# A change to a kernel

A Trainium2 kernel in raw Bass. Each change is traced through the code before it is run; then its result is given, and at the end why.

## The inputs

From the reference program:

~~~python
D_MODEL = 1024
BATCH = 1
SEQ = 256
DEPTH = 2
N_MIXERS = 2
N_RET_LAYERS = (DEPTH + 1) // 2
N_CONV_LAYERS = DEPTH // 2
RET_HEADS = D_MODEL // 256
RET_QK_DIM = D_MODEL // RET_HEADS
RET_V_DIM = 2 * D_MODEL // RET_HEADS
RET_CHUNK = 128
ROPE_BASE = 10000.0
CONV_WIDTH = 31
FF_DIM = 7 * D_MODEL // 2
N_EXPERTS = 8
TOP_K = 2
EPS = 1e-6
kernel_name = "hybrid_retention_conformer_moe"
_drawn_inputs = setup_inputs
def setup_inputs(seed: int = 0) -> dict:
    key = jax.random.key(seed)
    ks = jax.random.split(key, 20)
    f32 = jnp.float32
    D, F, E = D_MODEL, FF_DIM, N_EXPERTS
    ret_in = 2 * RET_HEADS * RET_QK_DIM + 2 * RET_HEADS * RET_V_DIM
    ret_v = RET_HEADS * RET_V_DIM
    def nrm(k, shape, fan_in):
        return jax.random.normal(k, shape, f32) * (fan_in ** -0.5)
    def gain(k, shape):
        return 1.0 + 0.02 * jax.random.normal(k, shape, f32)
    def bias(k, shape):
        return 0.02 * jax.random.normal(k, shape, f32)
    return {
        "x": jax.random.normal(ks[0], (BATCH, SEQ, D), f32),
        "positions": jnp.broadcast_to(jnp.arange(SEQ, dtype=jnp.int32)[None, :], (BATCH, SEQ)),
        "norm_mix_g": gain(ks[1], (DEPTH, D)),
        "norm_ffn_g": gain(ks[2], (DEPTH, D)),
        "final_norm_g": gain(ks[3], (D,)),
        "ret_w_in": nrm(ks[4], (N_RET_LAYERS, D, ret_in), D),
        "ret_w_out": nrm(ks[5], (N_RET_LAYERS, ret_v, D), ret_v),
        "conv_w_pw1": nrm(ks[6], (N_CONV_LAYERS, D, 2 * D), D),
        "conv_b_pw1": bias(ks[7], (N_CONV_LAYERS, 2 * D)),
        "conv_w_dw": nrm(ks[8], (N_CONV_LAYERS, CONV_WIDTH, D), CONV_WIDTH),
        "conv_b_dw": bias(ks[9], (N_CONV_LAYERS, D)),
        "conv_ln_g": gain(ks[10], (N_CONV_LAYERS, D)),
        "conv_ln_b": bias(ks[11], (N_CONV_LAYERS, D)),
        "conv_w_pw2": nrm(ks[12], (N_CONV_LAYERS, D, D), D),
        "conv_b_pw2": bias(ks[13], (N_CONV_LAYERS, D)),
        "ffn_w_gu": nrm(ks[14], (N_RET_LAYERS, D, 2 * F), D),
        "ffn_w_down": nrm(ks[15], (N_RET_LAYERS, F, D), F),
        "moe_w_router": nrm(ks[16], (N_CONV_LAYERS, D, E), D),
        "moe_w_gu": nrm(ks[17], (N_CONV_LAYERS, E, D, 2 * F), D),
        "moe_w_down": nrm(ks[18], (N_CONV_LAYERS, E, F, D), F),
    }
def setup_inputs(seed=0):
    import zlib
    import numpy as np
    out = dict(_drawn_inputs(seed))
    spreads = {}
    factors = {'final_norm_g': 9.07,
     'conv_b_pw1': 3.942,
     'conv_ln_g': 2.844,
     'conv_ln_b': 6.661,
     'conv_b_pw2': 4.827}
    for name, (base, spread) in spreads.items():
        noise = np.random.default_rng([zlib.crc32(name.encode()), seed]).standard_normal(out[name].shape)
        drawn = base * np.exp(spread * noise) if base else spread * noise
        out[name] = __import__('jax').numpy.asarray(drawn.astype(out[name].dtype))
    for name, factor in factors.items():
        out[name] = (out[name] * factor).astype(out[name].dtype)
    return out
~~~

## The kernel

This version passes the check below. Parts that the changes do not touch are left out, as marked.

~~~python
import numpy as np
import concourse.bass as bass
from concourse import mybir
from contextlib import ExitStack
SEQ, D, P = 256, 1024, 128
TILES = SEQ // P
HEADS, DQK, DV = 4, 256, 512
FF, NE = 3584, 8
TAPS = 31
EPS = 1e-6
BANK = 512
DC = D // P
RAW, SPLIT = 6, 3
BLK = 2048
STEPS = FF // BANK
STEP_BLOCKS = 6
# ... lines 17 to 20 left out
B_MOE = B_PW2 + 4
# ... lines 22 to 24 left out
MOE_BLOCKS = STEPS * STEP_BLOCKS
# ... lines 26 to 28 left out
SOLO, MAINS, SIDE = 3, 4, 7
B_MAIN = B_MOE + SOLO * MOE_BLOCKS
S_MAIN = STEPS + SOLO * STEPS
MIXED = 8
ROUND = STEPS + 2
def trunk(nc, x, positions, norm_mix_g, norm_ffn_g, final_norm_g, ret_w_in, ret_w_out, conv_w_pw1,
# ... lines 35 to 39 left out
    with ctx:
        ctx.enter_context(nc.allow_non_contiguous_dma(reason="small vectors"))
        cursor = [(nc.sbuf_base + 63) // 64 * 64]
        def at(name, shape, dt, where=None):
            size = int(np.prod(shape[1:])) * 4
            off = cursor[0] if where is None else where
            if where is None:
                cursor[0] += (size + 63) // 64 * 64
            assert off + size <= nc.sbuf_usable_end, (name, off + size)
            return nc.alloc_sbuf_tensor_at(name, shape, dt, offset=off)
# ... lines 50 to 52 left out
        res = at("res", [P, TILES, D], f32)
# ... lines 54 to 87 left out
        S = at("S", [P, 2, 384], f32, r_at + 8192)
# ... lines 89 to 102 left out
        conv_at = stage_at + 16384
# ... lines 104 to 110 left out
        warm = at("warm", [P, 2], f32, conv_at + 16384 + 9152 + 12288)
        diag = at("diag", [P, 8, P], f32, stage_at + 8192)
        zh = at("zh", [P, TILES, D], f32r, conv_at)
        zl = at("zl", [P, TILES, D], f32r, conv_at + 8192)
        hT32 = at("hT32", [P, DC, SEQ], f32, conv_at + 16384)
        m_at = conv_at + 24576
        yh = at("yh", [P, 2, D], f32r, m_at)
        yl = at("yl", [P, 2, D], f32r, m_at + 8192)
        onehot = at("onehot", [P, TILES, 2 * P], f32r, m_at + 16384)
        onehotT = at("onehotT", [P, 2, SEQ], f32r, m_at + 18432)
# ... lines 121 to 131 left out
        comb = at("comb", [P, TILES, NE + 1], f32, m_at + 23232)
# ... lines 133 to 136 left out
        z_rows = nc.dram_tensor("z_rows", (SEQ + 1, D), f32, kind="Internal").ap()
        table = nc.dram_tensor("slot_table", (2 * NE * P, 1), f32, kind="Internal").ap()
        by_slot = table.rearrange("(p n) o -> p (n o)", p=P)
        xg = at("xg", [P, 4, D], f32, conv_at)
# ... lines 141 to 145 left out
        both = at("both", [P, TILES], f32, m_at + 21760)
        cell = at("cell", [P, 2, TILES], f32, m_at + 21824)
        second = at("second", [P, 2, TILES], f32, m_at + 21888)
        address = at("address", [P, 2, TILES], i32, m_at + 21952)
# ... lines 150 to 155 stand in the diff
        side_hid = at("side_hid", [P, TILES, BANK], f32, conv_at + 4096)
        side_hT = at("side_hT", [P, 4, TILES, 2 * P], f32r, conv_at + 8192)
        side_onehot = at("side_onehot", [P, TILES, 2 * P], f32r, gains_at + 4096)
        side_onehotT = at("side_onehotT", [P, 2, SEQ], f32r, gains_at + 6144)
        X = [xx[:, :, 0, :], xx[:, :, 1, :], xb0, xb1]
        bank = [ctx.enter_context(nc.psum_tensor(f"bank{i}", [P, BANK], f32)) for i in range(8)]
        def sem(name):
            return ctx.enter_context(nc.semaphore(name))
# ... lines 164 to 166 left out
        pe_done = sem("pe_done")
# ... lines 168 to 196 left out
        res_done = sem("res_done")
# ... lines 198 to 255 left out
        gate1_out = sem("gate1_out")
        gate1_ps = sem("gate1_ps")
        onehot0_done = sem("onehot0_done")
        wr_done = sem("wr_done")
# ... lines 260 to 265 stand in the diff
        side_ohT_ps = sem("side_ohT_ps")
        side_ohT_done = sem("side_ohT_done")
        side_gather_ps = sem("side_gather_ps")
        side_silu_done = sem("side_silu_done")
# ... lines 270 to 280 left out
        yh_done = sem("yh_done")
        yl_done = sem("yl_done")
        scat_ps = sem("scat_ps")
# ... lines 284 to 289 left out
        DOWN = [[bank[4], bank[5]], [bank[6], bank[7]]]
        PE_TAPS = [(c, k) for c in range(VECTOR_CHUNKS, DC) for k in range(TAPS)]
        def pw1_bank(q):
            return 4 * ((q + 1) % 2)
        def taps_to(chunk):
            return sum(c <= chunk for c, k in PE_TAPS)
# ... lines 296 to 301 stand in the diff
        SIDE_ROWS = [b[:, :].rearrange("p (c t n) -> p c t n", c=2, t=2) for b in SCAT_SIDE]
        def need_of(eng, e):
            return eng.value_load(plan[0:1, 0, bass.ds(e + 1, 1)], min_val=0, max_val=3)
        def need_before(eng, e):
# ... lines 306 to 310 left out
        def _(sp):
            for t in range(TILES):
                sp.dma_start(res[:, t, :], x[0, t * P:(t + 1) * P, :]).then_inc(L[f"x{t}"], 16)
# ... lines 314 to 318 left out
            def cols(w, half, col):
# ... lines 320 to 322 left out
            for n in range(12):
                for half in range(2):
                    load(2 * n + half, cols(ret_w_in[0], half, n * BANK))
# ... lines 326 to 336 left out
            def gu(w, base, s, six=0):
                for half in range(2):
                    load(base + half, cols(w, half, s * BANK), six)
# ... lines 340 to 407 left out
            for t in range(TILES):
                for h in range(2):
                    sp.wait_ge(z_done, 16 + 2 * t + h + 1)
                    cols = slice(h * BANK, (h + 1) * BANK)
                    sp.dma_start(out[0, t * P:(t + 1) * P, cols], z[:, t, cols]).then_inc(out_done, 16)
            sp.wait_ge(out_done, 64)
        @block.gpsimd
        def _(pool):
# ... lines 416 to 432 left out
            nc.gpsimd.memset(onehotT[:, :, :].bitcast(f32), 0.0).then_inc(moe_set, 1)
            nc.gpsimd.memset(comb[:, :, 0:1], 0.0).then_inc(moe_set, 1)
            nc.gpsimd.memset(rk[:, 5, 0, :], 0.0).then_inc(moe_set, 1)
            nc.gpsimd.memset(fill[:, :], float(SEQ)).then_inc(fill_set, 1)
            nc.gpsimd.memset(tot[:, 0:1], 0.0).then_inc(yh_done, 2)
            nc.gpsimd.memset(tot[:, 1:2], 0.0).then_inc(yl_done, 2)
            nc.gpsimd.memset(tot[:, 2:3], 0.0).then_inc(scat_ps, 2)
# ... lines 440 to 443 left out
            def build_onehot(dst, place):
                for h in range(2):
                    for n in range(2 * TILES):
                        at_ = n % 2 * P + h * HALF
                        last = nc.gpsimd.tensor_scalar(dst[:, n // 2, at_:at_ + HALF], iota[:, h * HALF:(h + 1) * HALF],
                                                       slot[:, place, n, h:h + 1], None, ALU.is_equal)
# ... lines 450 to 469 left out
            own(nc.gpsimd.tensor_tensor(flat[1], flat[1], flat[0], ALU.subtract), 1)
# ... lines 471 to 473 left out
            def fetch(buffer, place, tile):
                return nc.gpsimd.indirect_dma_start(
                    out=xg[:, buffer, :], out_offset=None, in_=z_rows,
# ... lines 477 to 482 stand in the diff
                    pool.wait_ge(rows2_in, 16 * min(place - 1, SOLO - 1))
                fetch(0, place, 0).then_inc(rows_in, 16)
                if place < SOLO:
                    fetch(1, place, 1).then_inc(rows2_in, 16)
                build_onehot(onehot, place).then_inc(onehot_done, 1)
                if place == 1:
                    for t in range(2):
                        fetch(2 + t, SIDE, t).then_inc(side_rows_in, 16)
                    build_onehot(side_onehot, SIDE).then_inc(side_onehot_done, 1)
            root(4)
        @block.scalar
        def _(act):
# ... lines 495 to 502 left out
            def squares(k, tiles=range(TILES)):
                for t in tiles:
# ... lines 505 to 507 left out
                    else:
                        act.wait_ge(res_done, 2 * (k - 1 if k < 4 else k - 1 + NE) + t + 1)
                    dst = unread[:, t, :] if k == 1 else unread3[:, t, :] if k == 3 else z[:, t, :]
                    nc.scalar.activation(dst, res[:, t, :], ACT.Square, accum_out=ss[:, t:t + 1]).then_inc(ss_done, 1)
# ... lines 512 to 514 left out
            def hi(base, six=0):
                act.wait_ge(arrived[base % RAW], 16 * transfers(base) + 16 * six)
                if base >= SPLIT:
                    act.wait_ge(pe_done, base - SPLIT + 1 + 6 * six)
                nc.scalar.activation(whi[base % SPLIT][:, :], raw[base % RAW][:, :], ACT.Copy).then_inc(hi_done, 1)
            def xh_evac(k, tiles=range(TILES)):
                for t in tiles:
                    for q in range(2):
                        act.wait_ge(zT_done, 4 * k + 2 * t + q + 1)
                        nc.scalar.activation(xh[:, 4 * q:4 * q + 4, t, :],
                                             bank[2 * t + q][:, :].rearrange("p (c n) -> p c n", c=4),
                                             ACT.Copy).then_inc(xh_done, 1)
# ... lines 527 to 533 left out
            def vg(n):
                act.wait_ge(pe_done, 2 * n + 2)
# ... lines 536 to 541 left out
            for n in range(1, 12):
                hi(2 * n)
                hi(2 * n + 1)
                if n == 1:
                    act.wait_ge(small_ps, 1)
                    nc.scalar.activation(smallT[:, :], bank[4][:, 256:304], ACT.Copy).then_inc(small_sb, 1)
                    nc.scalar.activation(wdwT[:, :], bank[4][:, 0:248], ACT.Copy).then_inc(small_sb, 1)
# ... lines 549 to 556 left out
            for h in range(HEADS):
                act.wait_ge(qkT_done, 2 * h + 1)
                nc.scalar.activation(qT[:, 2 * h:2 * h + 2, :], bank[QKT[2 * h]][:, :].rearrange("p (c n) -> p c n", c=2),
                                     ACT.Copy).then_inc(qTc, 1)
# ... lines 561 to 566 left out
            def oTh_evac(h):
                for t in range(TILES):
                    act.wait_ge(oT_ps, 2 * h + t + 1)
                    nc.scalar.activation(oTh[:, 4 * h:4 * h + 4, t * P:(t + 1) * P],
                                         bank[6 + t][:, :].rearrange("p (c n) -> p c n", c=4), ACT.Copy).then_inc(oTh_done, 1)
# ... lines 572 to 593 left out
            def silu(s, before, tiles, scaled=False):
                act.wait_ge(pe_done, before)
# ... lines 596 to 644 left out
            def gate_sigmoid(q):
                act.wait_ge(pe_done, B_PW1 + 2 * q + 2)
# ... lines 647 to 685 left out
            for t in range(TILES):
                act.wait_ge(lnr_done, 1)
                nc.scalar.activation(diag[:, t, :], ident, ACT.Copy, scale=lnv[:, 1, t:t + 1]).then_inc(lnd_done, 1)
            for c in range(DC):
# ... lines 690 to 692 left out
                nc.scalar.activation(xh[:, c, :, :], y[:, c, :].rearrange("p (t n) -> p t n", t=TILES), ACT.Copy).then_inc(vh_done, 1)
# ... lines 694 to 696 left out
            for t in range(TILES):
# ... lines 698 to 700 left out
                nc.scalar.activation(hT32[:, 0:4, t * P:(t + 1) * P],
                                     bank[2 * t][:, :].rearrange("p (c n) -> p c n", c=4), ACT.Copy).then_inc(hT32_done, 1)
# ... lines 703 to 731 left out
            def y_hi(used):
                act.wait_ge(pe_done, used)
                for n in range(2):
                    nc.scalar.activation(yh[:, 0, n * BANK:(n + 1) * BANK], DOWN[0][n][:, :], ACT.Copy).then_inc(yh_done, 1)
            def y_hi2(used):
                act.wait_ge(pe_done, used)
# ... lines 738 to 763 left out
            def gate_out(s, before):
                act.wait_ge(pe_done, before)
                act.wait_ge(hid_done, 2 * s)
                act.wait_ge(hT_ps, 2 * s)
                nc.scalar.activation(gate_in, bank[0][:, :], ACT.Copy).then_inc(silu_done, 1)
            def up_out(before):
                act.wait_ge(pe_done, before)
                nc.scalar.activation(up_in, bank[2][:, :], ACT.Copy).then_inc(hid_done, 1)
# ... lines 772 to 775 left out
            def hidT_hi(s):
                act.wait_ge(hid_done, 2 * s)
                nc.scalar.activation(hT[:, :, 0, HALF:P], hidT, ACT.Copy).then_inc(hTh_done, 1)
# ... lines 779 to 802 left out
            def side_gates_out(before):
                act.wait_ge(pe_done, before)
                nc.scalar.activation(side_hid[:, 1, :], SIDE_BANKS[1][:, :], ACT.Copy).then_inc(gate1_out, 1)
# ... lines 806 to 858 left out
            def plain_step(s, kind, six):
                base = B_MAIN + 28
                hidden_hi(s, kind)
                for j in range(2, 5):
                    hi(base + j, six)
                gates(s, base + 2 + 6 * six, kind)
                hi(base + 5, six)
                hi(base + 6, six)
                ups(s, base + 4 + 6 * six, kind)
                hi(base + 7, six)
            def side_y_hi():
                act.wait_ge(side_done, 1)
                act.wait_ge(tile1_free, 2 * MAINS)
                for n in range(2):
                    nc.scalar.activation(yh[:, 0, n * BANK:(n + 1) * BANK], SIDE_DOWN[0][n][:, :], ACT.Copy).then_inc(yh_done, 1)
                nc.scalar.activation(yh[:, 1, :], acc[:, :], ACT.Copy).then_inc(side_yh_done, 1)
# ... lines 875 to 883 left out
            def main_onehotT_out(i):
                act.wait_ge(ohT_ps, i + SOLO + 1)
                nc.scalar.activation(onehotT[:, 0, :], bank[3][:, 0:SEQ], ACT.Copy).then_inc(ohT_done, 1)
            xh_gathered(0)
            act.wait_ge(zl_done, 2)
            for t in range(TILES):
                nc.scalar.activation(z[:, t, :], z[:, t, :], ACT.Copy, scale=rstd[:, t:t + 1]).then_inc(zn_done, 1)
# ... lines 891 to 913 left out
            with act.If(need_of(act, SOLO) < 1):
                gate_out(S_MAIN, B_MAIN + 2)
# ... lines 916 to 918 left out
                gate_silu(S_MAIN)
            with act.Else():
                silu(S_MAIN, B_MAIN + 2, 1)
# ... lines 922 to 924 left out
            nc.scalar.activation(onehotT[:, 0, :], bank[5][:, 0:SEQ], ACT.Copy).then_inc(ohT_done, 1)
            act.wait_ge(side_ohT_ps, 1)
            nc.scalar.activation(side_onehotT[:, :, :], bank[4][:, :].rearrange("p (s n) -> p s n", s=2),
                                 ACT.Copy).then_inc(side_ohT_done, 1)
            act.wait_ge(side_gather_ps, 1)
            for q in range(4):
                for t, xb in enumerate((xb0, xb1)):
                    nc.scalar.activation(xb[:, 2 * q:2 * q + 2, 0:P], SIDE_ROWS[q][:, :, t, :],
                                         ACT.Copy).then_inc(side_xh_done, 1)
            with act.Fori(0, MAINS - 1) as i:
# ... lines 935 to 944 left out
                y_hi(B_MAIN + 54 + 6 * six)
# ... lines 946 to 950 left out
                    next_main(i, FULL)
            main_onehotT_out(MAINS - 1)
            with act.If(need_of(act, SOLO + MAINS - 1) < 1):
# ... lines 954 to 960 stand in the diff
            seq = [0]
            def own(ins):
                seq[0] += 1
                ins.then_inc(dve_seq, 1)
                dve.wait_ge(dve_seq, seq[0])
            def lo(base, six=0):
                dve.wait_ge(hi_done, base + 1 + 6 * six)
                nc.vector.tensor_tensor(wlo[base % SPLIT][:, :], raw[base % RAW][:, :],
                                        whi[base % SPLIT][:, :].bitcast(f32), ALU.subtract).then_inc(lo_done, 1)
            def mean_square(k, t):
                dve.wait_ge(ss_done, 2 * k + t + 1)
                nc.vector.tensor_scalar(ms[:, t:t + 1], ss[:, t:t + 1], 1.0 / D, EPS, ALU.mult, ALU.add).then_inc(ms_done, 1)
            def normalise(k, t, halves=(0, 1)):
                dve.wait_ge(L[f"gain{k}"], 16)
                dve.wait_ge(rstd_done, 2 * k + t + 1)
                for h in halves:
                    cols = slice(h * BANK, (h + 1) * BANK)
                    nc.vector.scalar_tensor_tensor(z[:, t, cols], res[:, t, cols], rstd[:, t:t + 1],
                                                   gains[:, k % 2, cols], ALU.mult, ALU.mult).then_inc(z_done, 1)
# ... lines 980 to 985 left out
            def xl_evac(k, tiles=range(TILES)):
                for t in tiles:
                    for q in range(2):
                        dve.wait_ge(xh_done, 4 * k + 2 * t + q + 1)
                        nc.vector.tensor_tensor(xl[:, 4 * q:4 * q + 4, t, :],
                                                bank[2 * t + q][:, :].rearrange("p (c n) -> p c n", c=4),
                                                xh[:, 4 * q:4 * q + 4, t, :].bitcast(f32),
                                                ALU.subtract).then_inc(xl_done, 1)
            def normalise_first(t):
                dve.wait_ge(gain_ps, 1)
                dve.wait_ge(rstd_done, t + 1)
                for h in range(2):
                    cols = slice(h * BANK, (h + 1) * BANK)
                    nc.vector.scalar_tensor_tensor(z[:, t, cols], res[:, t, cols], rstd[:, t:t + 1],
# ... lines 1000 to 1029 left out
            def rope(n):
                dve.wait_ge(pe_done, 2 * n + 2)
# ... lines 1032 to 1066 left out
            def head(h):
# ... lines 1068 to 1076 left out
                for t in range(TILES):
                    m = 2 * h + t
                    nc.vector.scalar_tensor_tensor(o[:, h, t, :], bank[OB[h] + t][:, :], mv[:, m, 0:1], sg[:, h, t, :],
                                                   ALU.subtract, ALU.mult).then_inc(o_free, 1)
            def oTl_evac(h):
                for t in range(TILES):
                    dve.wait_ge(oTh_done, 2 * h + t + 1)
                    nc.vector.tensor_tensor(oTl[:, 4 * h:4 * h + 4, t * P:(t + 1) * P],
                                            bank[6 + t][:, :].rearrange("p (c n) -> p c n", c=4),
                                            oTh[:, 4 * h:4 * h + 4, t * P:(t + 1) * P].bitcast(f32),
                                            ALU.subtract).then_inc(oTl_done, 1)
# ... lines 1088 to 1106 left out
            def residual(n, used, banks=DOWN):
                for t in range(TILES):
                    if t == 0:
                        dve.wait_ge(half_down, n)
                    else:
                        dve.wait_ge(pe_done, used)
                    for h in range(2):
                        cols = slice(h * BANK, (h + 1) * BANK)
                        last = nc.vector.tensor_tensor(res[:, t, cols], banks[t][h][:, :], res[:, t, cols], ALU.add)
                    last.then_inc(res_done, 1)
# ... lines 1117 to 1121 left out
            def add_banks(t, banks):
                for h in range(2):
                    cols = slice(h * BANK, (h + 1) * BANK)
                    last = nc.vector.tensor_tensor(res[:, t, cols], banks[t][h][:, :], res[:, t, cols], ALU.add)
                last.then_inc(res_done, 1)
            def times_gain(k, t):
                dve.wait_ge(L[f"gain{k}"], 16)
                dve.wait_ge(res_done, 2 * k - 1 + t)
                for h in range(2):
                    cols = slice(h * BANK, (h + 1) * BANK)
                    nc.vector.tensor_tensor(z[:, t, cols], res[:, t, cols], gains[:, k % 2, cols], ALU.mult).then_inc(z_done, 1)
# ... lines 1133 to 1136 left out
            dve.wait_ge(pe_done, B_FFN)
# ... lines 1138 to 1143 left out
            def hidden_scaled(s, used):
                dve.wait_ge(pe_done, used)
# ... lines 1146 to 1150 left out
            def hidden(s, used, tiles):
                dve.wait_ge(pe_done, used)
# ... lines 1153 to 1169 left out
            def vl(c):
                dve.wait_ge(vh_done, c + 1)
                nc.vector.tensor_tensor(xl[:, c, :, :], y[:, c, :].rearrange("p (t n) -> p t n", t=TILES),
                                        xh[:, c, :, :].bitcast(f32), ALU.subtract).then_inc(vl_done, 1)
# ... lines 1174 to 1322 left out
            nc.vector.tensor_scalar(planf[:, 3, :], planf[:, 0, :], -float(HALF), HALF - 1.0, ALU.mult,
                                    ALU.add).then_inc(res_done, 2)
# ... lines 1325 to 1328 left out
            for t in range(TILES):
                place = rk[:, 5, t, :]
# ... lines 1331 to 1343 left out
            for t in range(TILES):
                dve.wait_ge(zh_done, t + 1)
                nc.vector.scalar_tensor_tensor(zl[:, t, :], z[:, t, :], rstd[:, t:t + 1], zh[:, t, :].bitcast(f32),
                                               ALU.mult, ALU.subtract).then_inc(zl_done, 1)
# ... lines 1348 to 1354 left out
            def xl_gathered(e, banks=bank):
                for q in range(2):
                    dve.wait_ge(xeh_done, 2 * e + q + 1)
                    nc.vector.tensor_tensor(xl[:, 4 * q:4 * q + 4, 0, :], banks[q][:, :].rearrange("p (c n) -> p c n", c=4),
                                                   xh[:, 4 * q:4 * q + 4, 0, :].bitcast(f32), ALU.subtract).then_inc(xel_done, 1)
# ... lines 1360 to 1378 left out
            def later_slots():
# ... lines 1380 to 1386 left out
                for t in range(TILES):
                    place = sorted4[:, t, 1:NE]
# ... lines 1389 to 1417 left out
            def y_lo(e):
                for n in range(2):
                    dve.wait_ge(yh_done, 2 * e + n + 1)
                    cols = slice(n * BANK, (n + 1) * BANK)
                    nc.vector.tensor_tensor(yl[:, 0, cols], DOWN[0][n][:, :], yh[:, 0, cols].bitcast(f32),
                                            ALU.subtract).then_inc(yl_done, 1)
            def y_lo2(n2):
                dve.wait_ge(y2h_done, n2 + 1)
                for n in range(2):
                    cols = slice(n * BANK, (n + 1) * BANK)
                    last = nc.vector.tensor_tensor(yl[:, 1, cols], DOWN[1][n][:, :], yh[:, 1, cols].bitcast(f32), ALU.subtract)
                last.then_inc(y2l_done, 1)
            def accumulate(e, banks=SCAT, share_at=None, halves=(0, 1)):
                for n in halves:
                    dve.wait_ge(scat_ps, 2 * e + n + 1)
                    for t in range(TILES):
                        cols = slice(n * BANK, (n + 1) * BANK)
                        last = nc.vector.scalar_tensor_tensor(res[:, t, cols], banks[2 * t + n][:, :],
                                                              comb[:, t, bass.ds(e if share_at is None else share_at, 1)],
                                                              res[:, t, cols],
                                                              ALU.mult, ALU.add)
                        if n == 1:
                            last.then_inc(res_done, 1)
                return last
# ... lines 1442 to 1467 left out
            def hidT_lo(s):
                dve.wait_ge(hTh_done, s)
                nc.vector.tensor_tensor(hT[:, :, 0, P:P + HALF], hidT, hT[:, :, 0, HALF:P].bitcast(f32),
                                        ALU.subtract).then_inc(hTl_done, 1)
            def expert_few(e):
                six, done = STEPS * e, STEPS * e + STEPS
                with dve.If(e > 0):
                    y_lo(e)
                    lo(B_MOE + 2, six)
                    lo(B_MOE + 3, six)
                    accumulate(e)
# ... lines 1479 to 1481 left out
                with dve.Fori(0, STEPS - 1) as i:
# ... lines 1483 to 1491 left out
            def hidden_lo(s, kind):
                if kind == FEW:
                    hidT_lo(s)
                else:
                    hTl_evac(s, 1)
            def side_hidden(n, used):
                dve.wait_ge(pe_done, used)
# ... lines 1499 to 1502 left out
            def side_hT_lo(n):
                dve.wait_ge(side_hTh_done, n)
                for t in range(TILES):
                    last = nc.vector.tensor_tensor(side_hT[:, :, t, P:2 * P],
                                                   SIDE_BANKS[t][:, :].rearrange("p (c n) -> p c n", c=4),
# ... lines 1508 to 1513 stand in the diff
                    last = nc.vector.tensor_tensor(acc[:, cols], SIDE_DOWN[1][h][:, :], acc[:, cols], ALU.add)
                last.then_inc(tile1_free, 1)
            def mixed_steps(i, w, kind):
# ... lines 1517 to 1523 stand in the diff
                        lo(b + j, six)
                    if k == 2:
                        side_hT_lo(n)
# ... lines 1527 to 1529 left out
                    lo(b + 6, six)
                    lo(b + 7, six)
                    if kind == FEW:
# ... lines 1533 to 1543 stand in the diff
                    hidden(s, B_MAIN + 58 + 6 * six, 1)
                lo(B_MAIN + 58, six)
# ... lines 1546 to 1554 stand in the diff
                    hidden(s, base + 4 + 6 * six, 1)
# ... lines 1556 to 1562 stand in the diff
                    cols = slice(n * BANK, (n + 1) * BANK)
                    nc.vector.tensor_tensor(yl[:, 0, cols], SIDE_DOWN[0][n][:, :], yh[:, 0, cols].bitcast(f32),
                                            ALU.subtract).then_inc(yl_done, 1)
                dve.wait_ge(side_yh_done, 1)
                nc.vector.tensor_tensor(yl[:, 1, :], acc[:, :], yh[:, 1, :].bitcast(f32), ALU.subtract).then_inc(side_yl_done, 1)
# ... lines 1568 to 1579 stand in the diff
                nc.vector.tensor_scalar(doubled[:, :, 1], sorted4[:, 2, :], P + HALF + 0.5, None, ALU.is_lt)
                nc.vector.tensor_scalar(twice[:, :], iota[:, 0:NE], 2.0, 1.0, ALU.mult, ALU.add)
                nc.vector.reduce_sum(token[:, 2:3], earlier, AX.X)
                own(nc.vector.tensor_scalar(mark[:, :, :], ranks, 0.5, None, ALU.is_gt))
# ... lines 1584 to 1588 left out
                own(nc.vector.tensor_tensor(cell[:, 1, :], both[:, :], cell[:, 0, :], ALU.subtract))
# ... lines 1590 to 1601 left out
            with dve.Fori(0, SOLO) as e:
# ... lines 1603 to 1610 left out
                lo(B_MOE + MOE_BLOCKS, STEPS * e)
                xl_gathered(e + 1)
                lo(B_MOE + MOE_BLOCKS + 1, STEPS * e)
                with dve.If(need > 1):
                    y_lo2(wide_before(dve, e))
            y_lo(SOLO)
# ... lines 1617 to 1623 stand in the diff
                lo(B_MAIN + 5)
            with dve.Else():
                hidden(S_MAIN, B_MAIN + 4, 1)
                lo(B_MAIN + 4)
                lo(B_MAIN + 5)
            for q in range(4):
                dve.wait_ge(side_xh_done, 2 * q + 2)
                for t, xb in enumerate((xb0, xb1)):
                    last = nc.vector.tensor_tensor(xb[:, 2 * q:2 * q + 2, P:2 * P], SIDE_ROWS[q][:, :, t, :],
                                                   xb[:, 2 * q:2 * q + 2, 0:P].bitcast(f32), ALU.subtract)
                if q % 2:
                    last.then_inc(tile1_free if q == 3 else side_xl_done, 1)
            with dve.Fori(0, MAINS - 1) as i:
# ... lines 1637 to 1644 left out
                y_lo(i + SOLO + 1)
                lo(B_MAIN + 56, six)
                accumulate(i + SOLO + 1, SCAT_MAIN, halves=(0,))
                lo(B_MAIN + 57, six)
                accumulate(i + SOLO + 1, SCAT_MAIN, halves=(1,))
                with dve.If(need_of(dve, i + SOLO + 1) < 1):
                    next_main(i, FEW)
                with dve.Else():
                    next_main(i, FULL)
            with dve.If(need_of(dve, SOLO + MAINS - 1) < 1):
# ... lines 1655 to 1663 stand in the diff
            def columns_hi(base, dst, half, t, kind):
                for c in range(4):
                    kc, wh = 4 * half + c, whi[base % SPLIT][:, c * BANK:(c + 1) * BANK]
                    if kind == HALF_FULL:
# ... lines 1668 to 1677 left out
            def columns(base, acc, half, ready=None, tiles=TILES, six=0):
                pe.wait_ge(hi_done, base + 1 + 6 * six)
                for t in range(tiles):
                    if ready is not None:
                        pe.wait_ge(xl_done, ready + 2 * t + 2)
                    columns_hi(base, acc[t], half, t, FULL)
                    if t == 0:
                        pe.wait_ge(lo_done, base + 1 + 6 * six)
                    last = columns_lo(base, acc[t], half, t, FULL)
                last.then_inc(pe_done, 1)
            def rows(base, ah, al, first_chunk, start, stop, six=0, banks=DOWN):
                pe.wait_ge(hi_done, base + 1 + 6 * six)
                slot_ = base % SPLIT
                for t in range(TILES):
                    for c in range(2):
                        kc = first_chunk + c
                        for n in range(2):
                            wh = whi[slot_][:, c * D + n * BANK:c * D + (n + 1) * BANK]
# ... lines 1696 to 1699 left out
                    for c in range(2):
                        for n in range(2):
                            wl = wlo[slot_][:, c * D + n * BANK:c * D + (n + 1) * BANK]
# ... lines 1703 to 1706 left out
                last.then_inc(pe_done, 1)
# ... lines 1708 to 1713 left out
            def expert_gates(base, half, need, six):
                pe.wait_ge(hi_done, base + 1 + 6 * six)
                with pe.If(need < 1):
                    block_columns(base, bank[0], half, 0, HALF_FULL, six).then_inc(pe_done, 1)
                with pe.Else():
                    with pe.If(need > 1):
                        block_columns(base, bank[1], half, 1, FULL, six)
                    block_columns(base, bank[0], half, 0, FULL, six).then_inc(pe_done, 1)
            def expert_ups(base, half, need, six):
                pe.wait_ge(hi_done, base + 1 + 6 * six)
                with pe.If(need < 1):
                    block_columns(base, bank[2], half, 0, HALF_FULL, six).then_inc(pe_done, 1)
                with pe.Else():
# ... lines 1727 to 1731 left out
                    block_columns(base, bank[2], half, 0, FULL, six).then_inc(pe_done, 1)
# ... lines 1733 to 1754 left out
            def expert_rows(base, first_chunk, stop, need, six):
                pe.wait_ge(hi_done, base + 1 + 6 * six)
                with pe.If(need < 1):
                    block_rows(base, first_chunk, stop, 0, HALF_FULL, six).then_inc(pe_done, 1)
                with pe.Else():
# ... lines 1760 to 1764 left out
                    block_rows(base, first_chunk, stop, 0, FULL, six).then_inc(pe_done, 1)
# ... lines 1766 to 1937 left out
            def channels(q, half):
                base = B_PW1 + 2 * q + half
                acc = [bank[pw1_bank(q) + m][:, 0:SEQ].rearrange("p (t n) -> p t n", t=TILES) for m in range(4)]
# ... lines 1941 to 2093 left out
            def scatter(e, tiles, banks=SCAT, back=onehotT, halves=(0, 1)):
                for n in halves:
                    cols = slice(n * BANK, (n + 1) * BANK)
                    pe.wait_ge(yl_done, 2 * e + n + 1)
                    for t in range(TILES):
                        for s in range(tiles):
                            dst, where = banks[2 * t + n][:, :], back[:, s, t * P:(t + 1) * P]
                            nc.tensor.matmul(dst, where, yh[:, s, cols], start=s == 0, stop=False)
                            last = nc.tensor.matmul(dst, where, yl[:, s, cols], start=False, stop=s == tiles - 1)
                    last.then_inc(scat_ps, 1)
# ... lines 2104 to 2114 left out
            def opening_gates(e, need):
                six = STEPS * e
                for half in range(2):
# ... lines 2118 to 2120 left out
                    with pe.If(need < 1):
                        block_columns(base, bank[0], half, 0, HALF_FULL, six).then_inc(pe_done, 1)
                    with pe.Else():
                        with pe.If(need > 1):
                            block_columns(base, bank[0], half, 0, FULL, six)
                        with pe.Else():
                            block_columns(base, bank[0], half, 0, FULL, six).then_inc(pe_done, 1)
            def expert(e, need):
# ... lines 2129 to 2136 left out
                with pe.If(e > 0):
                    pe.wait_ge(yl_done, 2 * e + 1)
                    scatter_before(e)
                with pe.If(need > 1):
                    pe.wait_ge(xel2_done, wide_before(pe, e) + 1)
                    gates_first(1, six).then_inc(pe_done, 2)
# ... lines 2143 to 2146 left out
                pe.wait_ge(res_done, 2 * e + 8)
# ... lines 2148 to 2185 left out
            def main_columns(base, dst, half, need, six):
                pe.wait_ge(hi_done, base + 1 + 6 * six)
                with pe.If(need < 1):
                    block_columns(base, dst, half, 0, HALF_FULL, six).then_inc(pe_done, 1)
                with pe.Else():
                    block_columns(base, dst, half, 0, FULL, six).then_inc(pe_done, 1)
# ... lines 2192 to 2198 left out
            def main_rows(base, first_chunk, stop, need, six):
                pe.wait_ge(hi_done, base + 1 + 6 * six)
                with pe.If(need < 1):
                    block_rows(base, first_chunk, stop, 0, HALF_FULL, six).then_inc(pe_done, 1)
                with pe.Else():
                    block_rows(base, first_chunk, stop, 0, FULL, six).then_inc(pe_done, 1)
# ... lines 2205 to 2220 left out
            def side_columns(base, half, need, six):
# ... lines 2222 to 2226 left out
                block_columns(base, SIDE_BANKS[0], half, 2, FULL, six).then_inc(pe_done, 1)
# ... lines 2228 to 2240 left out
            def side_rows(base, r, need, six):
# ... lines 2242 to 2250 left out
                block_rows(base, 2 * r, False, 0, FULL, six, SIDE_DOWN, False, side_hT).then_inc(pe_done, 1)
# ... lines 2252 to 2282 left out
            def next_main(i, need):
# ... lines 2284 to 2298 left out
                pe.wait_ge(res_done, 2 * e + 8)
                clear(DOWN[0])
# ... lines 2301 to 2308 left out
            pe.wait_ge(yl_done, 2 * SOLO + 1)
            scatter_before(SOLO)
            pe.wait_ge(hTl_done, S_MAIN)
            main_ups(B_MAIN, S_MAIN, need, 0)
            pe.wait_ge(res_done, 2 * SOLO + 8)
# ... lines 2314 to 2317 left out
            main_turn(S_MAIN, need)
# ... lines 2319 to 2321 left out
            clear(DOWN[0])
            side_need = need_of(pe, SIDE)
            for i in range(MAINS - 1):
# ... lines 2325 to 2328 left out
                else:
                    with pe.Fori(0, 2) as w:
# ... lines 2331 to 2334 left out
            nothing(bank[6])
            nothing(bank[7]).then_inc(side_done, 1)
            six, s = ROUND * (MAINS - 1), S_MAIN + STEPS * (MAINS - 1)
# ... lines 2338 to 2349 stand in the diff
    mats = np.zeros((P, 6, P), f)
    mats[:, 0] = np.eye(P)
    mats[:, 1] = i[:, None] < i[None, :]
    mats[:, 2] = 1
    mats[:, 3] = i[None, :]
    mats[:, 5] = 1.0 / D
# ... lines 2356 to 2373 left out
def kernel(**inputs):
# ... lines 2375 to 2382 left out
    args.append(nc.dram_tensor("out_h", (1, SEQ, D), mybir.dt.float32, kind="ExternalOutput").ap())
# ... lines 2384 to 2386 left out
~~~

## The check

Each version is built for the chip and then run in the instruction-level simulator with its race detector on. The run must end, and the outputs must be finite and agree with the reference within bounds. A version can fail by a data race, a semaphore race, a deadlock, NaN or inf, wrong values, a read of memory that it has not written, or a refusal by the build. The simulator fills memory that was never written with NaN and refuses most reads of bytes that still belong to an earlier tile.

## Change 1, to the kernel above

~~~diff
--- before.py
+++ after.py
@@ -150,6 +150,8 @@
         doubled = at("doubled", [P, NE, 2], f32, m_at + 22016)
         low = at("low", [P, NE, 2], f32, m_at + 22080)
         folded = at("folded", [P, NE, 2], f32, m_at + 22144)
+        last_yh = at("last_yh", [P, D], f32r, conv_at + 8192)
+        last_yl = at("last_yl", [P, D], f32r, conv_at + 12288)
         xb0 = at("xb0", [P, DC, 2 * P], f32r, conv_at + 16384)
         xb1 = at("xb1", [P, DC, 2 * P], f32r, z_at)
         acc = at("acc", [P, D], f32, m_at + 12288)
@@ -260,6 +262,7 @@
         lgT_ps = sem("lgT_ps")
         lgT_done = sem("lgT_done")
         tile1_done = sem("tile1_done")
+        acc_set = sem("acc_set")
         side_done = sem("side_done")
         order_done = sem("order_done")
         side_onehot_done = sem("side_onehot_done")
@@ -296,6 +299,7 @@
         SCAT = bank[4:8]
         SCAT_MAIN = [bank[1], bank[4], bank[3], bank[5]]
         ROWS_MAIN = [bank[0], bank[2]]
+        SCAT_LAST = [bank[0], bank[2], bank[4], bank[5]]
         SIDE_BANKS = [bank[1], bank[3]]
         SIDE_DOWN = [[bank[6], bank[7]], [bank[1], bank[3]]]
         SCAT_SIDE = [bank[6], bank[7], bank[1], bank[3]]
@@ -477,6 +481,9 @@
                     in_offset=bass.IndirectOffsetOnAxis(ap=row_of[:, place, tile:tile + 1], axis=0))
             pool.wait_ge(z_stored, 32)
             for place in range(1, SIDE):
+                if place == SOLO + 1:
+                    pool.wait_ge(scat_ps, 2 * SOLO + 2)
+                    nc.gpsimd.memset(acc[:, :], 0.0).then_inc(acc_set, 1)
                 pool.wait_ge(ohT_ps, place)
                 if place > 1:
                     pool.wait_ge(rows_in, 16 * (place - 1))
@@ -954,7 +961,9 @@
                 last_round(FEW)
             with act.Else():
                 last_round(FULL)
-            y_hi(B_MOE + MOE_BLOCKS * NE)
+            act.wait_ge(pe_done, B_MOE + MOE_BLOCKS * NE)
+            for n in range(2):
+                nc.scalar.activation(last_yh[:, n * BANK:(n + 1) * BANK], DOWN[0][n][:, :], ACT.Copy).then_inc(yh_done, 1)
             squares(4)
         @block.vector
         def _(dve):
@@ -1508,6 +1517,7 @@
                                                    side_hT[:, :, t, 0:P].bitcast(f32), ALU.subtract)
                 last.then_inc(side_hTl_done, 1)
             def side_sum(n):
+                dve.wait_ge(acc_set, 1)
                 dve.wait_ge(tile1_done, n)
                 for h in range(2):
                     cols = slice(h * BANK, (h + 1) * BANK)
@@ -1517,7 +1527,8 @@
                 six, s, n = ROUND * i + 4 * w, S_MAIN + STEPS * i + 3 * w, 2 * i + w + 1
                 for k in range(3):
                     b = B_MAIN + 4 + MIXED * k
-                    hidden_lo(s + k + 1, kind)
+                    if k:
+                        hidden_lo(s + k + 1, kind)
                     if k == 2:
                         side_hidden(n, b + 6 * six)
                     for j in range(2, 5):
@@ -1533,11 +1544,12 @@
                         hidT_product(s + k + 1)
                     lo(b + 8, six)
                     lo(b + 9, six)
+                hidden_lo(s + 4, kind)
                 side_sum(n)
             def main_round(i, kind):
+                hidden_lo(S_MAIN + STEPS * i + 1, kind)
                 with dve.Fori(0, 2) as w:
                     mixed_steps(i, w, kind)
-                hidden_lo(S_MAIN + STEPS * (i + 1), kind)
             def next_main(i, kind):
                 six, s = ROUND * i, S_MAIN + STEPS * (i + 1)
                 if kind == FULL:
@@ -1546,9 +1558,8 @@
                 if kind == FEW:
                     hidT_product(s)
                 lo(B_MAIN + 59, six)
-            def plain_step(s, kind, six):
+            def plain_step(s, kind, six, last=False):
                 base = B_MAIN + 28
-                hidden_lo(s, kind)
                 for j in range(2, 6):
                     lo(base + j, six)
                 if kind == FULL:
@@ -1556,7 +1567,11 @@
                 lo(base + 6, six)
                 if kind == FEW:
                     hidT_product(s)
+                if last:
+                    hidden_lo(s + 1, kind)
                 lo(base + 7, six)
+                if not last:
+                    hidden_lo(s + 1, kind)
             def side_y_lo():
                 for n in range(2):
                     dve.wait_ge(yh_done, 2 * SIDE + n + 1)
@@ -1568,12 +1583,12 @@
             def last_round(kind):
                 i = MAINS - 1
                 six, s = ROUND * i, S_MAIN + STEPS * i
+                hidden_lo(s + 1, kind)
                 mixed_steps(i, 0, kind)
                 plain_step(s + 4, kind, six)
                 side_y_lo()
-                with dve.Fori(1, 3) as j:
-                    plain_step(s + 4 + j, kind, six + j)
-                hidden_lo(s + STEPS, kind)
+                plain_step(s + 5, kind, six + 1)
+                plain_step(s + 6, kind, six + 2, True)
             def row_addresses():
                 ranks = sorted4[:, 0:TILES, :]
                 nc.vector.tensor_scalar(doubled[:, :, 0], sorted4[:, 2, :], HALF + 0.5, None, ALU.is_lt)
@@ -1617,7 +1632,6 @@
             lo(B_MAIN + 2)
             lo(B_MAIN + 3)
             accumulate(SOLO)
-            nc.vector.memset(acc[:, :], 0.0)
             with dve.If(need_of(dve, SOLO) < 1):
                 lo(B_MAIN + 4)
                 hidT_product(S_MAIN)
@@ -1655,9 +1669,20 @@
                 last_round(FEW)
             with dve.Else():
                 last_round(FULL)
-            accumulate(SIDE, SCAT_SIDE, NE)
-            y_lo(NE)
-            accumulate(NE, SCAT, NE - 1)
+            accumulate(SIDE, SCAT_SIDE, NE, (0,))
+            for n in range(2):
+                dve.wait_ge(yh_done, 2 * NE + n + 1)
+                cols = slice(n * BANK, (n + 1) * BANK)
+                nc.vector.tensor_tensor(last_yl[:, cols], DOWN[0][n][:, :], last_yh[:, cols].bitcast(f32),
+                                        ALU.subtract).then_inc(yl_done, 1)
+            accumulate(SIDE, SCAT_SIDE, NE, (1,))
+            for t in range(TILES):
+                dve.wait_ge(scat_ps, 2 * NE + t + 1)
+                for n in range(2):
+                    cols = slice(n * BANK, (n + 1) * BANK)
+                    last = nc.vector.scalar_tensor_tensor(res[:, t, cols], SCAT_LAST[2 * t + n][:, :],
+                                                          comb[:, t, NE - 1:NE], res[:, t, cols], ALU.mult, ALU.add)
+                last.then_inc(res_done, 1)
             norm(4)
         @block.tensor
         def _(pe):
@@ -2338,12 +2363,18 @@
             with pe.Fori(0, 3) as j:
                 main_step(B_MAIN + 28, s + 4 + j, need, six + j)
             pe.wait_ge(side_yl_done, 1)
-            scatter(SIDE, 2, SCAT_SIDE, side_onehotT)
+            scatter(SIDE, 2, SCAT_SIDE, side_onehotT, (0,))
             pe.wait_ge(hTl_done, s + STEPS)
             main_rows(B_MAIN + 46, 0, False, need, six)
             main_rows(B_MAIN + 47, 2, True, need, six)
-            pe.wait_ge(res_done, 2 * SIDE + 8)
-            scatter(NE, 1)
+            scatter(SIDE, 2, SCAT_SIDE, side_onehotT, (1,))
+            for t in range(TILES):
+                for n in range(2):
+                    dst, cols = SCAT_LAST[2 * t + n][:, :], slice(n * BANK, (n + 1) * BANK)
+                    pe.wait_ge(yl_done, 2 * NE + n + 1 if t == 0 else 2 * NE + 2)
+                    nc.tensor.matmul(dst, onehotT[:, 0, t * P:(t + 1) * P], last_yh[:, cols], start=True, stop=False)
+                    last = nc.tensor.matmul(dst, onehotT[:, 0, t * P:(t + 1) * P], last_yl[:, cols], start=False, stop=True)
+                last.then_inc(scat_ps, 1)
 def constants():
     f = np.float32
     i = np.arange(P)
~~~

### Trace

1. The hunks, in order:
 - `last_yh`, `last_yl`: f32r [P, D] at conv_at + 8192 and + 12288.
 - `acc_set`: a new semaphore.
 - `SCAT_LAST`: banks 0, 2, 4, 5.
 - gpsimd: at place 4, wait scat_ps >= 8, clear `acc`, raise `acc_set`.
 - scalar, end: the last y goes to `last_yh` (yh_done 17, 18).
 - vector: `side_sum` waits for `acc_set`; `hidden_lo` moves in `mixed_steps`, `main_round`, `plain_step` and `last_round`; the Fori over plain steps is unrolled; the memset of `acc` goes.
 - vector, end: side half 0, `last_yl`, side half 1, then a per-tile last accumulation.
 - tensor, end: the side scatter is split around the last rows, the wait on res_done 2 * SIDE + 8 goes, and the last scatter writes `SCAT_LAST`.

2. New tiles. `side_hT` is 4*2*256*4 = 8192 bytes at conv_at + 8192, so `last_yh` (+8192 to +12288) and `last_yl` (+12288 to +16384) cover it exactly. xg buffers 2 and 3 and `zl` also lie there. Is anything still reading it? `act.wait_ge(pe_done, B_MOE + MOE_BLOCKS * NE)` precedes the write of `last_yh`, and by then TensorE has finished every weight block, the side rows among them. `last_yl` follows yh_done. `xb0` begins at +16384, outside. No growth, no overlap in time.

3. `acc` at m_at + 12288 is yl[:, 1, :]. Could the gpsimd memset hit a scatter still reading yl[:, 1]? scat_ps starts at 2 (the `tot` memset); scatters 1, 2 and 3 bring 4, 6, 8. `pool.wait_ge(scat_ps, 2 * SOLO + 2)` is 8, the end of both halves of scatter 3, which is the last with a second tile. The y_lo2 writes come before that scatter. The old vector memset also stood behind scat_ps 8. An SBUF f32 memset is legal on GpSimd.

4. Can that wait deadlock? TensorE runs `scatter_before(SOLO)` in the first main turn, on yl_done 7, which needs the gather of place 3. Place 3 is fetched an iteration before the new wait, and place 4 belongs to the following main expert. No cycle. `side_sum` waits `acc_set` >= 1, so its first read of `acc` sees zeros.

5. hidden_lo counts, round i, with s0 = S_MAIN + 7i. Old: w=0 gives s0+1, 2, 3; w=1 gives 4, 5, 6; then 7 after the loop. New: s0+1 before the loop; w=0 gives 2, 3 and, at its end, 4; w=1 gives 5, 6, 7. Last round: s+1; mixed gives 2, 3, 4; plain steps give 5, 6, 7. Same sequence, each once.

6. hidden_lo(s+4) now precedes `side_sum(n)`. Could its hTh_done wait for something `side_sum` releases? It needs ScalarE's hidden_hi, hence TensorE's turn of the step that just ended. `tile1_free` guards banks 1 and 3 for the next side gates. Those are probably the last two of a step's eight blocks, since `side_hidden` in k = 2 waits for pe_done b. TensorE's body is left out, so only the printed counts speak, and they show no cycle.

7. Last plain step: hidden_lo(s+7) comes before lo(base+7). ScalarE issues hi(base+7) inside its plain step, needing pe_done only to base+5, so it is not held by that lo. TensorE waits hTl_done s+STEPS before blocks 46 and 47, so lo(base+7) is needed only afterwards. `side_y_lo` now follows hidden_lo(s+5); ScalarE's `side_y_hi` depends on side_done and tile1_free 8, both earlier. No cycle.

8. End, TensorE. Side half 0 writes banks 6 and 1, half 1 banks 7 and 3; yl_done 15 and 16 follow the reads of banks 6 and 7, and side_yl_done stands behind the `acc` work. The last scatter writes banks 0 and 2 for t=0 (yl_done 17, 18) and 4 and 5 for t=1 (yl_done 18). Banks 4 and 5 have been read by both readers at 18; banks 0 and 2 held gates and ups used before hTl_done s+STEPS. The operands are f32r in SBUF, one bank per output. `last_yh` is ordered through yh_done to vector to yl_done. PSUM closes.

9. Counts: scat_ps goes 15, 16 (side), then 17 and 18 per tile, and vector waits `2 * NE + t + 1` = 17, 18. res_done gains 2 for side half 1 and 2 for the last tiles; `squares(4)` waits 2*(3+8)+t+1 = 23, 24. They agree.

10. The removed `pe.wait_ge(res_done, 2 * SIDE + 8)` (22). It guarded banks 6 and 7, which are no longer written, but did it also order anything on VectorE itself? Both accumulations read and write `res`. Old chain: accumulate(SIDE) raises res_done to 22, TensorE waits for it, scatters, raises scat_ps 17, and vector's accumulate(NE) waits for that. So the first write of `res` was known complete before its second read.

11. New order on vector: (a) side half 0 writes res[:, t, 0:512]; (b) last_yl raises yl_done 17 and 18; (c) side half 1 writes res[:, t, 512:1024], raising res_done to 22; (d) wait scat_ps 17; (e) res[:, 0, 0:512]; (f) read and write res[:, 0, 512:1024]. For (a) to (e): yl_done is raised after (a) on the in-order vector queue, and TensorE waits for it, so that half is ordered. For (c) to (f): scat_ps 17 needs yl_done 18, raised in (b), before (c). TensorE's own order adds only side scatter half 1, the producer of (c), not its consumer. No wait for res_done 21 or 22 stands on vector or TensorE before (f). The same holds for t=1: scat_ps 18 needs nothing newer than yl_done 18.

12. Does queue order on VectorE suffice? The Trainium skill's page "VectorE: DVE Perf Modes" says the DRAIN does not make a same-engine read-after-write safe and that a semaphore is needed. It also reports that one intervening operation removed the stale read on silicon, and here two stand between (c, t=0) and (f); that is a measurement of timing, not an ordering for the race detector. The kernel itself pays for such waits: `own` raises dve_seq and waits on the same engine, and `times_gain` waits res_done for `res` that vector itself wrote. So the write in (c) and the read in (f) have no edge.

13. Remaining: `norm(4)` follows through ScalarE's squares on res_done 23 and 24, raised per tile by the last instruction. This closes.

14. The moved memset, the hidden_lo order, the banks and the counts hold. The one fault is the unordered pair on res[:, t, 512:1024] between side half 1 and the last accumulation, met on every schedule in the sense that no semaphore joins them; values would likely still come out right. The forecast is a data race on `res`, with the doubt that the detector may accept in-order vector instructions.

Verdict before the run: it fails with a data race (chance of passing: 24 in 100).

### Result

The version failed with a data race.

~~~text
RaceCondition: Single-core race (core 0)
READ(res_61) without proper synchronization with prior op WRITE(res_61) which is DVE instruction #1081, but this READ is only synchronized with DVE instructions through #1080.
Prior Instruction I-5831 : DVE TensorScalarPtr wait:S[scat_ps]>=16 out=[dt.float32@res_61_set+512:[[2048, 128], [1, 512]]] in=[dt.float32@bank7_set:[[512, 128], [1, 512]], dt.float32@comb_125_set+8:[[18, 128], [1, 1]], dt.float32@res_61_set+512:[[2048, 128], [1, 512]]] op0=AluOpType.mult reverse0=False op1=AluOpType.add reverse1=False apply_transpose=False is_tensor_scalar_addr=False is_scalar_tensor_tensor=True is_tensor_tensor_scan=False negate_second_output=False  update:S[res_done]++1
Current Instruction I-5835 : DVE TensorScalarPtr out=[dt.float32@res_61_set+512:[[2048, 128], [1, 512]]] in=[dt.float32@bank2_set:[[512, 128], [1, 512]], dt.float32@comb_125_set+7:[[18, 128], [1, 1]], dt.float32@res_61_set+512:[[2048, 128], [1, 512]]] op0=AluOpType.mult reverse0=False op1=AluOpType.add reverse1=False apply_transpose=False is_tensor_scalar_addr=False is_scalar_tensor_tensor=True is_tensor_tensor_scan=False negate_second_output=False  update:S[res_done]++1
~~~

## Trying a fix

Step 11's pair (c) to (f): I-5831 (`bank7`, `scat_ps` 16) is tile 0 of side half 1, DVE #1081; I-5835 reads it from `bank2`. The known #1080 is the second `last_yl` subtraction. Waiting for `res_done` 22 after (c) covers both tiles.

~~~diff
--- before.py
+++ after.py
@@ -1677,4 +1677,5 @@
                                         ALU.subtract).then_inc(yl_done, 1)
             accumulate(SIDE, SCAT_SIDE, NE, (1,))
+            dve.wait_ge(res_done, 2 * SIDE + 8)
             for t in range(TILES):
                 dve.wait_ge(scat_ps, 2 * NE + t + 1)
~~~

Side half 1 raises `res_done` to 21 and 22, so the vector wait for 22 covers both writes before either tile of the last accumulation reads them. Its increments stand ahead of it on the same engine, so it cannot deadlock; 23 and 24 come after it and still serve `squares(4)`. No space or bank changes. A remaining risk is a fault in the closing norm, which the failed run never reached. Chance of passing: 91 in 100.

The patched version passed the check.

The pass confirms that the wait for 22 closes the reported pair and that nothing behind it fails; the version was not run on a chip. The patch cures the fault and keeps the change. It also holds tile 0 of the last accumulation until the side sums of both tiles are complete, which is more than the pair on tile 0 needs. Per-tile waits for `res_done` 21 and 22 inside the loop, before the `n == 1` instruction, would ask for less; they were not run.

## Why change 1 failed

The deciding rule is on the VectorE page of the Trainium skill: the DRAIN does not make a same-engine read-after-write safe. Before the change `pe.wait_ge(res_done, 2 * SIDE + 8)` carried that order through TensorE. The page also measured one intervening operation removing the stale read; two stand between here, so harm on a chip is unsettled (not run).

The trace in hindsight. Steps 10 and 11 decided it, and they hold. The message reports only tile 0 of the pair; the tile 1 pair of step 11 rests on the code, and the wait covers it too. The counts 8, 15 to 18, 22, 23 and 24 recount correctly. One clause of step 3 is false: scatter 3 is not the last with a second tile, because both halves of `scatter(SIDE, 2, ...)` also read yl[:, 1, :]. Those follow side_yl_done, behind the sums in `acc` and so behind acc_set, so step 3's conclusion about the memset stands. Step 6 rested on TensorE's omitted body with "probably", and step 8's claim on banks 0 and 2 also leans on omitted lines; the patched version's pass supports both in the simulator. Step 14's doubt is settled: the detector does not accept in-order vector instructions as ordered for this pair.

To carry over. When a change drops a cross-engine wait because its banks or buffers no longer clash, list every other pair that wait ordered, including an engine's own later read of what it wrote, here `res` between two accumulations on VectorE.
